# A change to a kernel

A Trainium2 kernel in Tile. Each change is traced through the code before it is run; then its result is given, and at the end why.

## The inputs

From the reference program:

~~~python
D_MODEL = 2048
BATCH = 1
SEQ = 256
DEPTH = 1
PLE_DIM = 256
N_HEADS = 16
HEAD_DIM = 128
D_ATTN = N_HEADS * HEAD_DIM
D_RNN = ((4 * D_MODEL // 3 + 255) // 256) * 256
N_RNN_BLOCKS = 16
RNN_BLOCK = D_RNN // N_RNN_BLOCKS
CONV_WIDTH = 4
LRU_C = 8.0
D_FF = ((8 * D_MODEL + 3 * 256 - 1) // (3 * 256)) * 256
Q_BLOCK = 128
EPS = 1e-6
IN_WIDTHS = (D_RNN, D_RNN, D_ATTN, D_ATTN, D_ATTN, D_MODEL, D_MODEL)
D_IN = sum(IN_WIDTHS)
IN_SPLIT_POINTS = tuple(int(v) for v in np.cumsum(IN_WIDTHS)[:-1])
DEPTH_2 = 2
D_MIX = D_MODEL
A_HEADS = 4
A_HEAD_DIM = 128
A_QK_HALF = A_HEAD_DIM // 2
D_A = A_HEADS * A_HEAD_DIM
B_HEADS = 8
B_HEAD_DIM = 128
D_B = B_HEADS * B_HEAD_DIM
DILATED_PATTERNS = ((128, 1), (512, 4), (2048, 16))
D_C = D_MIX - D_A - D_B
CONV_WIDTH_2 = 31
BLOCK = 128
N_BUCKETS = 32
MAX_DISTANCE = 2048
N_ATTN_HEADS = A_HEADS + B_HEADS
ALPHA = (2 * DEPTH_2) ** 0.25
BETA = (8 * DEPTH_2) ** -0.25
EPS_2 = 1e-5
D_IN_2 = sum(IN_SIZES)
def setup_inputs(seed=0):
    out = dict(first_inputs(seed))
    for name, value in second_inputs(seed + 1).items():
        if name != "x":
            out[name + "_2"] = value
    return out
def setup_inputs(seed=0):
    import zlib
    import numpy as np
    out = dict(_drawn_inputs(seed))
    spreads = {}
    factors = {'g_mix': 5.259,
     'b_rg_a': 8.0,
     'b_rg_x': 8.0,
     'q_gain': 8.0,
     'k_gain': 8.0,
     'g_ffn': 4.262,
     'g_ple': 27.907,
     'diff_lambda_2': 6.755,
     'diff_head_gain_2': 43.367,
     'conv_b_2': 8.0,
     'conv_ln_g_2': 41.856,
     'conv_ln_b_2': 38.124}
    for name, (base, spread) in spreads.items():
        noise = np.random.default_rng([zlib.crc32(name.encode()), seed]).standard_normal(out[name].shape)
        drawn = base * np.exp(spread * noise) if base else spread * noise
        out[name] = __import__('jax').numpy.asarray(drawn.astype(out[name].dtype))
    for name, factor in factors.items():
        out[name] = (out[name] * factor).astype(out[name].dtype)
    return out
~~~

## The kernel

This version passes the check below. Parts that the changes do not touch are left out, as marked.

~~~python
import math
from collections import deque
from contextlib import ExitStack, nullcontext
import numpy as np
import concourse.bass as bass
from concourse import mybir
from concourse._compat import with_exitstack
F32 = mybir.dt.float32
F32R = mybir.dt.float32r
AF = mybir.ActivationFunctionType
OP = mybir.AluOpType
AX = mybir.AxisListType
T = 256
D = 2048
KD = D // 128
D_RNN = 2816
KR = D_RNN // 128
RNN_BLOCK = 176
H1 = 16
D_FF = 5632
KF = D_FF // 128
EPS = 1e-6
EPS_2 = 1e-5
LRU_C = 8.0
DEPTH_2 = 2
A_H, B_H = 4, 8
TAPS = 31
ALPHA = (2 * DEPTH_2) ** 0.25
N_BUCKETS = 32
MAX_DISTANCE = 2048
NEG = -1e30
G = 8
LA = 3
WARM = 8
N_CHUNKS = 7852
NT = -(-N_CHUNKS // G)
COL_XR, COL_GR, COL_Q, COL_K, COL_V, COL_GA, COL_GB = 0, 22, 44, 60, 76, 92, 108
C2_AQ, C2_AK, C2_AV, C2_AG = 0, 4, 8, 12
C2_BQ, C2_BK, C2_BV, C2_BG = 16, 24, 32, 40
C2_CU, C2_CGLU, C2_CG = 48, 52, 56
VW = 512
VEC = {}
def _vec_layout():
    at = 0
    for name, n in (
        ("g_mix", KD), ("conv_w", 4 * KR), ("conv_b", KR), ("b_rg_a", KR), ("b_rg_x", KR),
        ("lru_lambda", KR), ("q_gain", 1), ("k_gain", 1), ("g_ffn", KD), ("g_ple", KD),
        ("head_gain0", 1), ("head_gain1", 1), ("dw0", 4 * TAPS), ("dw1", 4 * TAPS),
        ("cb0", 4), ("cb1", 4), ("clg0", 4), ("clg1", 4), ("clb0", 4), ("clb1", 4),
        ("ln0", 2 * KD), ("ln1", 2 * KD), ("lam0", 256), ("lam1", 256),
    ):
        VEC[name] = (at, n)
        at += n
    return at
NV = _vec_layout()
def rg_span(m):
    lo = (m * 128) // RNN_BLOCK * RNN_BLOCK
    hi = min(((m * 128 + 127) // RNN_BLOCK + 1) * RNN_BLOCK, D_RNN)
    return range(lo // 128, (hi - 1) // 128 + 1)
@with_exitstack
def hybrid_kernel(ctx, tc, wst, xin, pin, vec, cst, relb, onehot, out, order):
    nc = tc.nc
    V, S, PE = nc.vector, nc.scalar, nc.tensor
    fix = ctx.enter_context(tc.tile_pool(name="fix", bufs=1))
    pool = ctx.enter_context(tc.tile_pool(name="pool", bufs=1))
    wp = ctx.enter_context(tc.tile_pool(name="wp", bufs=1))
    ps = ctx.enter_context(tc.tile_pool(name="ps", bufs=1, space=bass.MemoryType.PSUM))
    dram = ctx.enter_context(tc.tile_pool(name="dram", bufs=1, space=bass.MemoryType.DRAM))
    ctx.enter_context(tc.manual_schedule(engines={mybir.EngineType.PE}))
    SETS = {AF.Ln: "natural_log_exp_and_others", AF.Exp: "natural_log_exp_and_others",
            AF.Sigmoid: "sigmoid_and_others", AF.Tanh: "sigmoid_and_others",
            AF.Silu: "silu_and_others", AF.Sqrt: "sqrt_and_others",
            AF.Gelu_apprx_tanh: "gelu_apprx_tanh_and_others"}
    epoch = {"set": None, "ins": []}
    after = mybir.DependencyInfo(mybir.DependencyClass.NoSync, mybir.DependencyReason.DATA)
    def act(o, i, func, **kw):
        if func not in SETS:
            return S.activation(o, i, func, **kw)
        if SETS[func] != epoch["set"]:
            p = S.preload_act_table_set(SETS[func]).ins
            for q in epoch["ins"]:
                tc.add_manual_dep(p, q.name, after, reason="table order")
            epoch["set"], epoch["ins"] = SETS[func], [p]
        r = S.activation(o, i, func, **kw)
        tc.add_manual_dep(r.ins, epoch["ins"][0].name, after, reason="table order")
        epoch["ins"].append(r.ins)
        return r
    uid = [0]
    def nm(s):
        uid[0] += 1
        return f"{s}_{uid[0]}"
    def ct(dt=F32, cols=256):
        return pool.tile([128, cols], dt, name=nm("c"), tag="c", bufs=95)
    def wt(cols=384):
        return pool.tile([128, cols], F32, name=nm("w"), tag="w", bufs=11)
    def st(cols=2):
        return pool.tile([128, cols], F32, name=nm("s"), tag="s", bufs=24)
    def pm(cols=256):
        return ps.tile([128, cols], F32, name=nm("pm"), tag="mm", bufs=4)
    def pa(cols=512):
        return ps.tile([128, cols], F32, name=nm("pa"), tag="at", bufs=2)
    def pst(cols=512):
        return ps.tile([128, cols], F32, name=nm("pst"), tag="st", bufs=2)
    x = fix.tile([128, KD, T], F32, name="x")
    sv = fix.tile([128, NV], F32, name="sv")
    cs = fix.tile([128, 640], F32, name="cs")
    gm = fix.tile([128, KD], F32, name="gm")
    nc.sync.dma_start(gm, vec[:, 0:KD])
    ident = cs[:, 0:128]
    negtri = cs[:, 128:256]
    maskneg = cs[:, 256:640]
    onesD = fix.tile([128, 128], F32, name="onesD")
    ones5 = fix.tile([128, 128], F32, name="ones5")
    ones1 = fix.tile([128, 128], F32, name="ones1")
    negones = fix.tile([128, 128], F32, name="negones")
    e6 = fix.tile([128, 1], F32, name="e6")
    e5 = fix.tile([128, 1], F32, name="e5")
    one = fix.tile([128, 1], F32, name="one")
    for t, val in ((onesD, 1.0 / D), (ones5, 1.0 / 512), (ones1, 1.0 / 128), (negones, -1.0),
                   (e6, EPS), (e5, EPS_2), (one, 1.0)):
        V.memset(t, val)
    eps_t = {EPS: e6, EPS_2: e5}
    def vcol(name, j=0):
        at, n = VEC[name]
        assert j < n
        return sv[:, at + j:at + j + 1]
    hi_t, lo_t = {}, {}
    state = {"prep": LA + 1}
    def prep(t):
        raw = wp.tile([128, G * 128], F32, name=nm("raw"), tag="raw", bufs=LA + 2)
        mid = G * 64 if t < 2 else 0
        if mid:
            nc.sync.dma_start(raw[:, :mid], wst[t, :, :mid])
            nc.sync.dma_start(x[:, 2 * t:2 * t + 2], xin[:, 2 * t:2 * t + 2])
        nc.sync.dma_start(raw[:, mid:], wst[t, :, mid:])
        if not mid and t < KD // 2:
            nc.sync.dma_start(x[:, 2 * t:2 * t + 2], xin[:, 2 * t:2 * t + 2])
        h = wp.tile([128, G * 128], F32R, name=nm("whi"), tag="whi", bufs=LA + 1)
        lo = wp.tile([128, G * 128], F32R, name=nm("wlo"), tag="wlo", bufs=LA + 1)
        n = 2 if t < 2 else 1
        for j in range(n):
            s = slice(j * G * 128 // n, (j + 1) * G * 128 // n)
            with tc.high_priority() if t >= KD // 2 else nullcontext():
                act(h[:, s], raw[:, s], AF.Copy)
                V.tensor_tensor(lo[:, s], raw[:, s], h[:, s].bitcast(F32), op=OP.subtract)
        hi_t[t], lo_t[t] = h, lo
    def wnext(key, kr, mc, n=1):
        i = len(order)
        t, c = divmod(i, G)
        assert c + n <= G
        while state["prep"] <= min(t + LA, NT - 1):
            prep(state["prep"])
            state["prep"] += 1
        for j in range(n):
            order.append((key, kr, mc + j))
        for old in [o for o in hi_t if o < t]:
            del hi_t[old], lo_t[old]
        s = slice(c * 128, (c + n) * 128)
        return hi_t[t][:, s], lo_t[t][:, s]
    def mm3(o, w, a, first, last):
        wh, wl = w
        ah, al = a
        PE.matmul(o, wh, ah, start=first, stop=False)
        PE.matmul(o, wh, al, start=False, stop=False)
        PE.matmul(o, wl, ah, start=False, stop=last)
    sides = deque()
    def nothing():
        pass
    def side(n=1):
        for _ in range(n):
            if sides:
                sides.popleft()()
    def flush():
        while sides:
            sides.popleft()()
    def proj(key, mc, ops, krs=None, cols=256, hooks={}, o=None):
        o = pm(cols) if o is None else o
        krs = list(krs if krs is not None else range(len(ops)))
        for j, (kr, a) in enumerate(zip(krs, ops)):
            if j in hooks:
                hooks[j]()
            mm3(o, wnext(key, kr, mc), a, j == 0, j == len(ops) - 1)
        return o
    def proj4(keys, ops, cols=256, hooks={}):
        os = [pm(cols) if j < 3 else pa(cols) for j in range(len(keys))]
        n = KD
        ws = [wnext(key, 0, mc) for key, mc in keys]
        for j in range(3):
            for o, w in zip(os, ws):
                PE.matmul(o, w[j // 2], ops[0][j % 2], start=j == 0, stop=False)
        for kr in range(1, n - 2):
            if kr in hooks:
                hooks[kr]()
            for o, (key, mc) in zip(os, keys):
                mm3(o, wnext(key, kr, mc), ops[kr], False, False)
        for o, (key, mc) in zip(os, keys):
            for kr in range(n - 2, n):
                mm3(o, wnext(key, kr, mc), ops[kr], False, kr == n - 1)
        return os
    def vproj(key, mc, ops, scale_cols, sides_between=True):
        os = [pm(512) for _ in range(2)]
        for kr, (ah, al) in enumerate(ops):
            wh, wl = wnext(key, kr, mc, 4)
            first, last = kr == 0, kr == len(ops) - 1
            for b, o in enumerate(os):
                tb = slice(b * 128, (b + 1) * 128)
                PE.matmul(o, ah[:, tb], wh, start=first, stop=False)
                PE.matmul(o, ah[:, tb], wl, start=False, stop=False)
                PE.matmul(o, al[:, tb], wh, start=False, stop=last)
            if sides_between and kr % 4 == 3:
                side()
        v = []
        for b, o in enumerate(os):
            row = []
            for j in range(2):
                t = ct()
                src = o[:, j * 256:(j + 1) * 256]
                if scale_cols is None:
                    act(t, src, AF.Copy)
                else:
                    act(t, src, AF.Copy, scale=scale_cols[:, b:b + 1])
                row += [t[:, 0:128], t[:, 128:256]]
            v.append(row)
        return v
    def split(src):
        h, lo = ct(F32R), ct(F32R)
        act(h, src, AF.Copy)
        V.tensor_tensor(lo, src, h.bitcast(F32), op=OP.subtract)
        return h, lo
    def split_g(src, gcol):
        h, lo = ct(F32R), ct(F32R)
        act(h, src, AF.Copy, scale=gcol)
        V.scalar_tensor_tensor(lo, src, gcol, h.bitcast(F32), op0=OP.mult, op1=OP.subtract)
        return h, lo
    def rsqrt(ms, eps, mk):
        y0, s = mk(), mk()
        act(y0, ms, AF.Ln, bias=eps_t[eps])
        act(y0, y0, AF.Exp, scale=-0.5)
        epoch["ins"].append(act(s, y0, AF.Square).ins)
        act(y0, y0, AF.Copy, scale=-0.5)
        V.scalar_tensor_tensor(s, ms, eps, s, op0=OP.add, op1=OP.mult)
        V.scalar_tensor_tensor(y0, s, -3.0, y0, op0=OP.add, op1=OP.mult)
        return y0
    def add_sq(acc, src, first, E=V):
        if first:
            return act(acc, src, AF.Square)
        t = ct()
        r = act(t, src, AF.Square)
        E.tensor_tensor(acc, acc, t, op=OP.add)
        return r
    def rms_scale(acc):
        p = pst()
        PE.matmul(p[:, :256], onesD, acc, start=True, stop=True)
        return rsqrt(p[:, :256], EPS, ct)
    warm = pa()
    for j in range(WARM):
        PE.matmul(warm[:, 0:128], ones5, onesD, start=True, stop=True)
    ops, acc, behind = [], ct(), []
    def first_ops(k):
        h, lo = ct(F32R), ct(F32R)
        if k % 2:
            V.tensor_scalar(h, x[:, k], gm[:, k:k + 1], None, op0=OP.mult)
        else:
            with tc.high_priority() if k == 0 else nullcontext():
                act(h, x[:, k], AF.Copy, scale=gm[:, k:k + 1])
        r = V.scalar_tensor_tensor(lo, x[:, k], gm[:, k:k + 1], h.bitcast(F32), op0=OP.mult, op1=OP.subtract)
        ops.append((h, lo))
        behind[:] = [r, add_sq(acc, x[:, k], k == 0, nc.gpsimd)]
    for t in range(LA + 1):
        prep(t)
        first_ops(2 * t)
        first_ops(2 * t + 1)
    rr = {}
    def late_loads():
        nc.sync.dma_start(sv, vec)
    def more_ops():
        k = len(ops)
        first_ops(k)
        first_ops(k + 1)
    def token_scale():
        with tc.high_priority():
            rr["R"] = rms_scale(acc)
        pc = pst()
        for b in range(2):
            PE.matmul(pc[:, 2 * b:2 * b + 2], acc[:, b * 128:(b + 1) * 128], onesD[:, 0:2], start=True, stop=True)
        rr["Rc"] = rsqrt(pc[:, 0:4:2], EPS, st)
    first4 = proj4([("w_in", COL_XR), ("w_in", COL_GR), ("w_in", COL_XR + 1), ("w_in", COL_GR + 1)], ops,
                   hooks={3: more_ops, 5: more_ops, 7: more_ops, 9: more_ops, 10: late_loads})
    for j, o in enumerate(first4):
        t = first4[j] = ct()
        with tc.high_priority():
            V.tensor_copy(t, o) if j % 2 else act(t, o, AF.Copy)
    sp = pool.tile([128, KR], F32, name="sp")
    cneg = pool.tile([128, KR], F32, name="cneg")
    cpos = pool.tile([128, KR], F32, name="cpos")
    a0 = VEC["lru_lambda"][0]
    lam = sv[:, a0:a0 + KR]
    stack = ExitStack()
    for r in behind:
        stack.enter_context(tc.issue_after(r.ins))
    qscale = pool.tile([128, 1], F32, name="qscale")
    V.tensor_scalar(qscale, vcol("q_gain"), 1.0 / math.sqrt(128.0), None, op0=OP.mult)
    act(sp, lam, AF.Abs)
    act(sp, sp, AF.Exp, scale=-1.0)
    act(sp, sp, AF.Ln, bias=one)
    V.tensor_scalar(cpos, lam, -1.0, 0.0, op0=OP.mult, op1=OP.max)
    V.tensor_tensor(sp, sp, cpos, op=OP.add)
    V.tensor_scalar(cneg, sp, -LRU_C, None, op0=OP.mult)
    V.tensor_scalar(cpos, sp, LRU_C, None, op0=OP.mult)
    nlams, gcols = [], []
    for layer in range(DEPTH_2):
        lam_init = 0.8 - 0.6 * math.exp(-0.3 * layer)
        nlam, gcol = fix.tile([128, 1], F32, name=f"nlam{layer}"), fix.tile([128, 1], F32, name=f"gcol{layer}")
# ... lines 314 to 318 left out
        act(ls, ls, AF.Exp)
        V.tensor_tensor(nlam, ls[:, 1:2], ls[:, 0:1], op=OP.subtract)
        V.tensor_scalar(nlam, nlam, -lam_init, None, op0=OP.add)
        V.tensor_scalar(gcol, vcol(f"head_gain{layer}"), 1.0 - lam_init, None, op0=OP.mult)
        nlams.append(nlam)
        gcols.append(gcol)
    stack.close()
    xc, xcs, gr, rt, it, yr = {}, {}, {}, {}, {}, {}
    def xr_job(m):
        o = first4[2 * m] if m < 2 else first5 if m == 2 else proj("w_in", COL_XR + m, ops)
        R = rr["R"]
        pad = wt(259)
        V.memset(pad[:, 0:3], 0.0)
        with tc.high_priority():
            V.tensor_tensor(pad[:, 3:259], o, R, op=OP.mult)
        c = ct()
        V.tensor_scalar(c, pad[:, 0:256], vcol("conv_w", m), vcol("conv_b", m), op0=OP.mult, op1=OP.add)
        for k in range(1, 4):
            V.scalar_tensor_tensor(c, pad[:, k:k + 256], vcol("conv_w", k * KR + m), c, op0=OP.mult, op1=OP.add)
        xc[m], xcs[m] = c, split(c)
    def gr_job(m):
        o = first4[2 * m + 1] if m < 2 else proj("w_in", COL_GR + m, ops)
        R = rr["R"]
        gr[m] = ct()
        with tc.high_priority():
            V.tensor_tensor(gr[m], o, R, op=OP.mult)
    def rg_job(m):
        span = rg_span(m)
        both = pm(512)
        for j, (key, d) in enumerate((("rg_a", rt), ("rg_x", it))):
            proj(key, m, [xcs[k] for k in span], span, o=both[:, j * 256:(j + 1) * 256])
            d[m] = ct()
        with tc.high_priority():
            for j, d in enumerate((rt, it)):
                act(d[m], both[:, j * 256:(j + 1) * 256], AF.Copy)
        for k in [k for k in xcs if all(k not in rg_span(mm) for mm in range(m + 1, KR))]:
            del xcs[k]
    at = {}
    def lru(ms):
        tt = {}
        def sig(ms):
            for m in ms:
                act(rt[m], rt[m], AF.Sigmoid, bias=vcol("b_rg_a", m))
                act(it[m], it[m], AF.Sigmoid, bias=vcol("b_rg_x", m))
        def tanh():
            for m in ms:
                tt[m] = ct()
                act(tt[m], rt[m], AF.Tanh, scale=cpos[:, m:m + 1])
                nc.gpsimd.tensor_tensor(it[m], it[m], xc.pop(m), op=OP.mult)
        def decay():
            for m in ms:
                act(rt[m], rt[m], AF.Exp, scale=cneg[:, m:m + 1])
                s = ct()
                act(s, rt[m], AF.Square)
                V.scalar_tensor_tensor(tt[m], s, 1.0, tt[m], op0=OP.add, op1=OP.mult)
        def gelu():
            for m in ms:
                act(gr[m], gr[m], AF.Gelu_apprx_tanh)
        def root():
            for m in ms:
                act(tt[m], tt[m], AF.Sqrt)
                nc.gpsimd.tensor_tensor(it[m], it[m], tt[m], op=OP.mult)
        def scan(ms):
            for m in ms:
                V.tensor_tensor_scan(tt[m], rt[m], it[m], initial=0.0, op0=OP.mult, op1=OP.add)
                V.tensor_tensor(gr[m], gr[m], tt[m], op=OP.mult)
                yr[m] = split(gr[m])
                del gr[m], rt[m], it[m], tt[m]
        h = (len(ms) + 1) // 2
        sides.extend([lambda: sig(ms[:h]), lambda: sig(ms[h:]), tanh, decay, gelu, root,
                      lambda: scan(ms[:h]), lambda: scan(ms[h:])])
    ready, batch = 0, []
    first5 = proj("w_in", COL_XR + 2, ops, hooks={8: token_scale})
    for m in range(KR):
        xr_job(m)
        side()
        gr_job(m)
        side()
        while ready < KR and rg_span(ready)[-1] <= m - min(2 if m < 4 else 1, KR - 1 - m):
            rg_job(ready)
            side()
            batch.append(ready)
            ready += 1
            if len(batch) == 4 or ready == KR:
                lru(tuple(batch))
                batch = []
    assert ready == KR
    R, Rc = rr["R"], rr["Rc"]
    nc.sync.dma_start(cs, cst[:, :640])
    gates = {}
    def gate_job(m, col):
        o = proj("w_in", col + m, ops)
        t = ct()
        with tc.high_priority():
            V.tensor_tensor(t, o, R, op=OP.mult)
        gates[m] = t
    for m in range(KD):
        gate_job(m, COL_GA)
        side()
    flush()
    for m in range(KD):
        act(gates[m], gates[m], AF.Sigmoid)
    yrl = [yr.pop(m) for m in range(KR)]
    for m in range(KD):
        o = proj("w_rnn_out", m, yrl)
        V.tensor_tensor(gates[m], o, gates[m], op=OP.mult)
    mixr = dict(gates)
    gates.clear()
    del yrl
    def head_norm(src, gcol):
        s = ct()
        act(s, src, AF.Square)
        p = pst()
        PE.matmul(p[:, :256], ones1, s, start=True, stop=True)
        return p
    def head_job(col, gcol):
        o = proj("w_in", col, ops)
        q = ct()
        with tc.high_priority():
            V.tensor_tensor(q, o, R, op=OP.mult)
        s = ct()
        act(s, q, AF.Square)
        def fin():
            p = pst()
            PE.matmul(p[:, :256], ones1, s, start=True, stop=True)
            r = rsqrt(p[:, :256], EPS, ct)
            V.scalar_tensor_tensor(q, q, gcol, r, op0=OP.mult, op1=OP.mult)
        return q, fin
    yo = {}
    def stick_stages(h, q, k, v0, v1):
        d = {}
        def s1():
            p = pa()
            PE.matmul(p[:, 0:256], k[:, 0:128], q, start=True, stop=True)
            PE.matmul(p[:, 256:384], k[:, 128:256], q[:, 128:256], start=True, stop=True)
            z, t = wt(), wt()
            V.tensor_tensor(z, p[:, :384], maskneg, op=OP.add)
            act(t, z, AF.Abs)
            act(t, t, AF.Exp, scale=-1.0)
            act(t, t, AF.Ln, bias=one)
            V.scalar_tensor_tensor(t, z, 0.0, t, op0=OP.max, op1=OP.add)
            d["z"], d["t"] = z, t
        def s2():
            p = pa()
            t, z = d["t"], d["z"]
            PE.matmul(p[:, 0:256], negtri, t[:, 0:256], start=True, stop=False)
            PE.matmul(p[:, 128:256], negones, t[:, 256:384], start=False, stop=True)
            PE.matmul(p[:, 256:384], negtri, t[:, 256:384], start=True, stop=True)
            V.tensor_tensor(z, p[:, :384], z, op=OP.add)
            act(z, z, AF.Exp)
        def s3():
            p = pa()
            w = d["z"]
            PE.matmul(p[:, 0:256], v0, w[:, 0:256], start=True, stop=False)
            PE.matmul(p[:, 128:256], v1, w[:, 256:384], start=False, stop=True)
            yo[h] = split(p[:, 0:256])
            d.clear()
        return s1, s2, s3
    def interleave(stages, urgent=False):
        n = len(stages)
        k = len(stages[0])
        def step(i):
            for j in range(k - 1, -1, -1):
                if 0 <= i - 2 * j < n:
                    with tc.high_priority() if urgent else nullcontext():
                        stages[i - 2 * j][j]()
        return [lambda i=i: step(i) for i in range(n + 2 * (k - 1))]
    for g in range(4):
        qs, ks = [], []
        late = []
        for lst, col, gc in ((qs, COL_Q, qscale), (ks, COL_K, vcol("k_gain"))):
            for j in range(4):
                q, fin = head_job(col + 4 * g + j, gc)
                lst.append(q)
                side()
                late.append(fin)
                if len(late) > 1:
                    late.pop(0)()
        v = vproj("w_in", COL_V + 4 * g, ops, Rc)
        late.pop(0)()
        flush()
        sides.extend(interleave([stick_stages(4 * g + j, qs[j], ks[j], v[0][j], v[1][j]) for j in range(4)]))
    del qs, ks, v, q, fin
    for m in range(KD):
        gate_job(m, COL_GB)
        side()
    flush()
    for m in range(KD):
        act(gates[m], gates[m], AF.Sigmoid)
    del ops
    yol = [yo.pop(h) for h in range(H1)]
    mix = []
    for m in range(KD):
        o = proj("w_attn_out", m, yol)
        V.tensor_tensor(gates[m], o, gates[m], op=OP.mult)
        V.tensor_tensor(gates[m], gates[m], mixr[m], op=OP.add)
        mix.append(split(gates[m]))
    gates.clear()
    mixr.clear()
    del yol
    ops = []
    acc = ct()
    for m in range(KD):
        o = proj("w_o", m, mix)
        V.tensor_tensor(x[:, m], o, x[:, m], op=OP.add)
        ops.append(split_g(x[:, m], vcol("g_ffn", m)))
        add_sq(acc, x[:, m], m == 0)
    del mix
    R = None
    bias = pool.tile([128, A_H + B_H, 256], F32, name="bias")
    rows = dram.tile([A_H + B_H, 384], F32, name="rows")
    scratch = dram.tile([A_H + B_H, 128, 384], F32, name="scratch")
    rel_sb = pool.tile([N_BUCKETS, A_H + B_H], F32, name="rel_sb")
    oh = pool.tile([N_BUCKETS, 384], F32, name="oh", tag="w", bufs=11)
    nc.gpsimd.dma_start(rel_sb, relb)
    nc.gpsimd.dma_start(oh, onehot)
    lc = wt()
    nc.gpsimd.dma_start(lc[:A_H + B_H], cst[:A_H + B_H, 640:1024])
    def bias_build():
        p = pa()
        PE.matmul(p[:A_H + B_H, :384], rel_sb, oh, start=True, stop=True)
        V.tensor_tensor(lc[:A_H + B_H], p[:A_H + B_H, :384], lc[:A_H + B_H], op=OP.add)
        nc.gpsimd.dma_start(rows, lc[:A_H + B_H])
        nc.gpsimd.dma_start(scratch, bass.AP(tensor=rows.tensor, offset=rows.offset,
                                             ap=[[384, A_H + B_H], [0, 128], [1, 384]]))
        nc.gpsimd.dma_start(bias, bass.AP(tensor=scratch.tensor, offset=scratch.offset + 127,
                                          ap=[[383, 128], [128 * 384, A_H + B_H], [1, 256]]))
    sides.append(bias_build)
    half = KF // 2
    for hf in range(2):
        hid = []
        for f in range(half):
            m = hf * half + f
            og = proj("w_ffn_gu", m, ops)
            ou = proj("w_ffn_gu", KF + m, ops) if R is None else None
            R = R if ou is None else rms_scale(acc)
            s = ct()
            V.tensor_tensor(s, og, R, op=OP.mult)
            act(s, s, AF.Silu)
            side()
            ou = ou or proj("w_ffn_gu", KF + m, ops)
            V.tensor_tensor(s, ou, s, op=OP.mult)
            hid.append(split(s))
        if hf:
            ops2, acc = [], ct()
            del ops
            psplit = []
            for k in range(2):
                t = ct()
                nc.gpsimd.dma_start(t, pin[:, k])
                psplit.append(split(t))
        for m in range(KD):
            o = proj("w_ffn_down", m, hid, range(hf * half, (hf + 1) * half))
# ... lines 572 to 574 left out
            if hf:
                ops2.append(split_g(x[:, m], vcol("g_ple", m)))
                add_sq(acc, x[:, m], m == 0)
        del hid
    flush()
# ... lines 580 to 582 left out
    for m in range(KD):
# ... lines 584 to 586 left out
        if m % 2:
            for j in range(2):
                pp.append(ct())
                with tc.high_priority():
                    if m % 4 == 1:
                        V.tensor_copy(pp[-1], both[:, j * 256:(j + 1) * 256])
                    else:
                        act(pp[-1], both[:, j * 256:(j + 1) * 256], AF.Copy)
    R = rms_scale(acc)
    nops = []
    for m in range(KD):
        o = proj("w_ple_gate", m, ops)
        t = ct()
        V.tensor_tensor(t, o, R, op=OP.mult)
        act(t, t, AF.Sigmoid)
        V.tensor_tensor(t, t, pp[m], op=OP.mult)
        V.tensor_tensor(x[:, m], x[:, m], t, op=OP.add)
        nops.append(split(x[:, m]))
    ops = nops
    del nops, pp, psplit
    def softmax(p, h, scale):
        s = wt()
        b = bias[:, h]
        V.scalar_tensor_tensor(s[:, 0:256], p[:, 0:256], scale, b, op0=OP.mult, op1=OP.add)
        V.scalar_tensor_tensor(s[:, 256:384], p[:, 256:384], scale, b[:, 128:256], op0=OP.mult, op1=OP.add)
        mx, l = st(), st()
        V.reduce_max(mx[:, 0:1], s[:, 0:256], axis=AX.X)
        V.reduce_max(mx[:, 1:2], s[:, 256:384], axis=AX.X)
        V.tensor_scalar(mx, mx, -1.0, None, op0=OP.mult)
        act(s[:, 0:256], s[:, 0:256], AF.Exp, bias=mx[:, 0:1], accum_out=l[:, 0:1])
        act(s[:, 256:384], s[:, 256:384], AF.Exp, bias=mx[:, 1:2], accum_out=l[:, 1:2])
        V.reciprocal(l, l)
        return s, l
    def scale_rows(s, l):
        V.tensor_scalar(s[:, 0:256], s[:, 0:256], l[:, 0:1], None, op0=OP.mult)
        V.tensor_scalar(s[:, 256:384], s[:, 256:384], l[:, 1:2], None, op0=OP.mult)
    def scores(q, k, lo, hi):
        p = pa()
        PE.matmul(p[:, 0:256], q[lo:hi, 128:256], k[lo:hi, :], start=True, stop=True)
        PE.matmul(p[:, 256:384], q[lo:hi, 0:128], k[lo:hi, 0:128], start=True, stop=True)
        return p
    def transposed(s):
        p = pa()
        PE.transpose(p[:, 0:128], s[:, 256:384], ident)
        PE.transpose(p[:, 128:256], s[:, 0:128], ident)
        PE.transpose(p[:, 256:384], s[:, 128:256], ident)
        w = wt()
        act(w, p[:, :384], AF.Copy)
        return w
    def weighted(w, v0, v1):
        p = pa()
        PE.matmul(p[:, 0:256], v0, w[:, 0:256], start=True, stop=False)
        PE.matmul(p[:, 128:256], v1, w[:, 256:384], start=False, stop=True)
        return p[:, 0:256]
    def dil_stages(h, q, k, v0, v1, res):
        d = {}
        def s1():
            d["s"], l = softmax(scores(q, k, 0, 128), A_H + h, 128.0 ** -0.5)
            scale_rows(d["s"], l)
        def s2():
            d["w"] = transposed(d.pop("s"))
        def s3():
            o = weighted(d.pop("w"), v0, v1)
            t = ct()
            V.tensor_copy(t, o)
            res[h] = t
        return s1, s2, s3
    def diff_stages(h, q, k, v0, v1, nlam, gcol, res):
        d = {}
        def s1():
            d["a"], l = softmax(scores(q, k, 0, 64), h, 64.0 ** -0.5)
            scale_rows(d["a"], l)
        def s1b():
            s, l = softmax(scores(q, k, 64, 128), h, 64.0 ** -0.5)
            a = d["a"]
            V.tensor_tensor(l, l, nlam.to_broadcast([128, 2]), op=OP.mult)
            V.scalar_tensor_tensor(a[:, 0:256], s[:, 0:256], l[:, 0:1], a[:, 0:256], op0=OP.mult, op1=OP.add)
            V.scalar_tensor_tensor(a[:, 256:384], s[:, 256:384], l[:, 1:2], a[:, 256:384], op0=OP.mult, op1=OP.add)
        def s2():
            d["w"] = transposed(d.pop("a"))
        def s3():
            o = weighted(d.pop("w"), v0, v1)
            t, s = ct(), ct()
            act(t, o, AF.Copy)
            act(s, o, AF.Square)
            d["t"], d["s"] = t, s
        def s4():
            t = d.pop("t")
            p = pst()
            PE.matmul(p[:, :256], ones1, d.pop("s"), start=True, stop=True)
            r = rsqrt(p[:, :256], EPS_2, ct)
            V.scalar_tensor_tensor(t, t, gcol, r, op0=OP.mult, op1=OP.mult)
            res[h] = t
        return s1, s1b, s2, s3, s4
    for layer in range(DEPTH_2):
        W = f"w_in_2_{layer}"
        lam_init = 0.8 - 0.6 * math.exp(-0.3 * layer)
        nlam, gcol = nlams[layer], gcols[layer]
        hp, cacc = [], []
        dq = deque()
        def folded(o):
            wgb = st()
            t = ct()
            with tc.high_priority():
                V.tensor_copy(wgb, o[:, 256:258])
                V.tensor_scalar(wgb[:, 0:1], wgb[:, 0:1], -1.0, None, op0=OP.mult)
                V.scalar_tensor_tensor(t, ln["mean"], wgb[:, 0:1], o[:, 0:256], op0=OP.mult, op1=OP.add)
            V.tensor_tensor(t, t, ln["r"], op=OP.mult)
            return t, wgb[:, 1:2]
        def glu(c, u, g):
            s = ct()
            act(s, g[0], AF.Sigmoid, **({} if g[1] is None else {"bias": g[1]}))
            pad = wt(286)
            V.memset(pad[:, 0:30], 0.0)
            if u[1] is None:
                V.tensor_tensor(pad[:, 30:286], u[0], s, op=OP.mult)
            else:
                V.scalar_tensor_tensor(pad[:, 30:286], u[0], u[1], s, op0=OP.add, op1=OP.mult)
            hp.append(pad)
            a = ct()
            cacc.append(a)
            def tap(k):
                wcol = vcol(f"dw{layer}", 4 * k + c)
                if k == 0:
                    V.tensor_scalar(a, pad[:, 0:256], wcol, vcol(f"cb{layer}", c), op0=OP.mult, op1=OP.add)
                else:
                    V.scalar_tensor_tensor(a, pad[:, k:k + 256], wcol, a, op0=OP.mult, op1=OP.add)
            for k in range(TAPS):
                dq.append(lambda k=k: tap(k))
        def bg(n):
            for _ in range(n):
                if dq:
                    dq.popleft()()
        if layer:
# ... lines 721 to 723 left out
            for c in range(4):
                if c > 1:
                    o4 += [folded(proj(W, col + c, dgs, cols=258)) for col in (C2_CU, C2_CGLU)]
                glu(c, o4[2 * c], o4[2 * c + 1])
                for m in range(4 * c, 4 * c + 4):
# ... lines 729 to 734 left out
        def plain(col):
            o = proj(W, col, ops)
            t = ct()
            with tc.high_priority():
                act(t, o, AF.Copy)
            return t
# ... lines 741 to 758 left out
        def conv_sum():
            s = ct()
            V.tensor_tensor(s, cacc[0], cacc[1], op=OP.add)
            V.tensor_tensor(s, s, cacc[2], op=OP.add)
            V.tensor_tensor(s, s, cacc[3], op=OP.add)
            cn["s"] = s
        def conv_center():
            p = pst()
            PE.matmul(p[:, :256], ones5, cn.pop("s"), start=True, stop=True)
            for c in range(4):
                V.tensor_tensor(cacc[c], cacc[c], p[:, :256], op=OP.subtract)
            q = ct()
            for c in range(4):
                add_sq(q, cacc[c], c == 0)
            cn["q"] = q
        def conv_norm():
            p = pst()
            PE.matmul(p[:, :256], ones5, cn.pop("q"), start=True, stop=True)
            r = rsqrt(p[:, :256], EPS_2, ct)
            for c in range(4):
                V.tensor_tensor(cacc[c], cacc[c], r, op=OP.mult)
# ... lines 780 to 806 left out
        def gated(key, kr, value):
            t = pre.pop(key)
            act(t, t, AF.Silu)
            V.tensor_tensor(t, value, t, op=OP.mult)
            yops.append((kr, split(t)))
# ... lines 812 to 830 left out
        last = layer == DEPTH_2 - 1
# ... lines 832 to 853 left out
        for m in range(KD):
# ... lines 855 to 858 left out
            if m == 1:
                p = pst()
                PE.matmul(p[:, :256], ones1, x[:, 0], start=True, stop=True)
                act(shift, p[:, :256], AF.Copy)
                V.tensor_tensor(x[:, 0], x[:, 0], shift, op=OP.subtract)
                centred(0)
                for j in range(1, KD):
                    V.scalar_tensor_tensor(x[:, j], x[:, j], ALPHA, shift, op0=OP.mult, op1=OP.subtract)
            V.tensor_tensor(x[:, m], x[:, m], o, op=OP.add)
            centred(m)
        sq = ct()
        act(sq, x[:, KD - 1], AF.Square)
        del yops, yo2
        ln = {}
        def stats():
            pd, pq = pst(), pst()
            PE.matmul(pd[:, 0:256], onesD, accd, start=True, stop=False)
            PE.matmul(pq[:, 0:256], onesD, accq, start=True, stop=False)
            PE.matmul(pd[:, 0:256], onesD, x[:, KD - 1], start=False, stop=True)
            PE.matmul(pq[:, 0:256], onesD, sq, start=False, stop=True)
            var, mean = ct(), ct()
            act(var, pd[:, 0:256], AF.Square)
            act(mean, pd[:, 0:256], AF.Copy)
            V.tensor_tensor(var, pq[:, 0:256], var, op=OP.subtract)
            ln["mean"], ln["r"] = mean, rsqrt(var, EPS_2, ct)
        def affine(m, E=S):
            g, b = (sv[:, lnat + 2 * m + j:lnat + 2 * m + j + 1] for j in range(2))
            if E is S:
                act(x[:, m], x[:, m], AF.Identity, bias=b, scale=g)
            else:
                E.tensor_scalar(x[:, m], x[:, m], g, b, op0=OP.mult, op1=OP.add)
        def normed(m):
            E = nc.gpsimd if m % 2 else V
            E.tensor_tensor(x[:, m], x[:, m], ln["mean"], op=OP.subtract)
            V.tensor_tensor(x[:, m], x[:, m], ln["r"], op=OP.mult)
            affine(m)
        if last:
            stats()
            P = nc.gpsimd
            def shift_by(E, lo, hi):
                E.tensor_tensor(x[:, lo:hi], x[:, lo:hi], ln["mean"].unsqueeze(1).to_broadcast([128, hi - lo, T]),
                                op=OP.subtract)
            def scale_by(E, lo, hi):
                E.tensor_tensor(x[:, lo:hi], x[:, lo:hi], ln["r"].unsqueeze(1).to_broadcast([128, hi - lo, T]), op=OP.mult)
            def store(lo, hi):
                nc.sync.dma_start(out[:, lo:hi], x[:, lo:hi])
            for lo in range(0, 12, 2):
                shift_by(V, lo, lo + 2)
            shift_by(P, 12, 14)
            shift_by(P, 14, 16)
            for m in (12, 13, 14, 15, 6, 7):
                scale_by(P, m, m + 1)
            for m in (0, 2, 4, 8, 10):
                scale_by(V, m, m + 2)
            for m in (0, 1, 12, 2, 3, 13, 4, 5, 14, 15):
                affine(m)
            for m in (8, 9, 10, 11, 6, 7):
                affine(m, V)
            store(0, 4)
            store(8, 12)
            store(12, 14)
            store(4, 6)
            store(6, 8)
            store(14, 16)
def _bucket(d):
    d = np.maximum(d, 0)
    exact = N_BUCKETS // 2
    df = np.maximum(d, 1).astype(np.float64)
    large = exact + (np.log(df / exact) / math.log(MAX_DISTANCE / exact) * (N_BUCKETS - exact)).astype(np.int64)
    return np.where(d < exact, d, np.minimum(large, N_BUCKETS - 1))
def _constants():
    c = np.zeros((128, 1024), np.float32)
    i = np.arange(128)
    c[:, 0:128] = np.eye(128)
    c[:, 128:256] = -(i[:, None] >= i[None, :]).astype(np.float32)
    m = np.where(i[:, None] < i[None, :], 0.0, NEG)
    c[:, 256:384] = m
    c[:, 512:640] = m
    t = 255 - np.arange(384)
    c[:A_H, 640:1024] = np.where(t >= 0, 0.0, NEG)
    n = (t <= 128).astype(int) + (t % 4 == 0) + (t % 16 == 0)
    c[A_H:A_H + B_H, 640:1024] = np.where((t >= 0) & (n > 0), np.log(np.maximum(n, 1)), NEG)
    oh = ((_bucket(t)[None, :] == np.arange(N_BUCKETS)[:, None]) & (t >= 0)[None, :]).astype(np.float32)
    return c, oh
def _pack_vectors(a):
    v = np.zeros((128, NV), np.float32)
    def put(name, z):
        at, n = VEC[name]
        v[:, at:at + n] = np.asarray(z).reshape(n, 128).T
# ... lines 948 to 956 left out
        at, n = VEC[f"lam{i}"]
# ... lines 958 to 976 left out
def kernel(**inputs):
# ... lines 978 to 982 left out
    def ein(name, shape):
        return nc.dram_tensor(name, shape, F32, kind="ExternalInput").ap()
# ... lines 985 to 987 left out
    out = nc.dram_tensor("out_dram", (128, KD, T), F32, kind="ExternalOutput").ap()
# ... lines 989 to 992 left out
    cst, onehot = _constants()
# ... lines 994 to 1006 left out
~~~

## The check

Each version is built for the chip and then run in the instruction-level simulator with its race detector on. The run must end, and the outputs must be finite and agree with the reference within bounds. A version can fail by a data race, a semaphore race, a deadlock, NaN or inf, wrong values, a read of memory that it has not written, or a refusal by the build. The simulator fills memory that was never written with NaN and refuses most reads of bytes that still belong to an earlier tile. Tile gives a tile its slot at its first write; tiles of one tag take their slots in the order in which the code first writes them, while other ready work may be reordered; a deadlock over slots is found when the kernel is built.

## Change 1, to the kernel above

~~~diff
--- before.py
+++ after.py
@@ -32,6 +32,7 @@
 G = 8
 LA = 3
 WARM = 8
+NW = 13
 N_CHUNKS = 7852
 NT = -(-N_CHUNKS // G)
 COL_XR, COL_GR, COL_Q, COL_K, COL_V, COL_GA, COL_GB = 0, 22, 44, 60, 76, 92, 108
@@ -90,9 +91,9 @@
         uid[0] += 1
         return f"{s}_{uid[0]}"
     def ct(dt=F32, cols=256):
-        return pool.tile([128, cols], dt, name=nm("c"), tag="c", bufs=95)
+        return pool.tile([128, cols], dt, name=nm("c"), tag="c", bufs=91)
     def wt(cols=384):
-        return pool.tile([128, cols], F32, name=nm("w"), tag="w", bufs=11)
+        return pool.tile([128, cols], F32, name=nm("w"), tag="w", bufs=NW)
     def st(cols=2):
         return pool.tile([128, cols], F32, name=nm("s"), tag="s", bufs=24)
     def pm(cols=256):
@@ -126,7 +127,7 @@
         return sv[:, at + j:at + j + 1]
     hi_t, lo_t = {}, {}
     state = {"prep": LA + 1}
-    def prep(t):
+    def prep(t, between=lambda: None):
         raw = wp.tile([128, G * 128], F32, name=nm("raw"), tag="raw", bufs=LA + 2)
         mid = G * 64 if t < 2 else 0
         if mid:
@@ -139,6 +140,8 @@
         lo = wp.tile([128, G * 128], F32R, name=nm("wlo"), tag="wlo", bufs=LA + 1)
         n = 2 if t < 2 else 1
         for j in range(n):
+            if j:
+                between()
             s = slice(j * G * 128 // n, (j + 1) * G * 128 // n)
             with tc.high_priority() if t >= KD // 2 else nullcontext():
                 act(h[:, s], raw[:, s], AF.Copy)
@@ -265,18 +268,27 @@
                 act(h, x[:, k], AF.Copy, scale=gm[:, k:k + 1])
         r = V.scalar_tensor_tensor(lo, x[:, k], gm[:, k:k + 1], h.bitcast(F32), op0=OP.mult, op1=OP.subtract)
         ops.append((h, lo))
-        behind[:] = [r, add_sq(acc, x[:, k], k == 0, nc.gpsimd)]
+        behind[:] = [r]
+    def squares(k):
+        for j in (k, k + 1):
+            behind.append(add_sq(acc, x[:, j], j == 0, nc.gpsimd))
+    def first_two(k):
+        first_ops(k)
+        first_ops(k + 1)
     for t in range(LA + 1):
-        prep(t)
-        first_ops(2 * t)
-        first_ops(2 * t + 1)
+        prep(t, lambda: first_two(2 * t))
+        if t > 1:
+            first_two(2 * t)
+        if t:
+            squares(2 * t - 2)
+    squares(2 * LA)
     rr = {}
     def late_loads():
         nc.sync.dma_start(sv, vec)
     def more_ops():
         k = len(ops)
-        first_ops(k)
-        first_ops(k + 1)
+        first_two(k)
+        squares(k)
     def token_scale():
         with tc.high_priority():
             rr["R"] = rms_scale(acc)
@@ -404,7 +416,6 @@
                 batch = []
     assert ready == KR
     R, Rc = rr["R"], rr["Rc"]
-    nc.sync.dma_start(cs, cst[:, :640])
     gates = {}
     def gate_job(m, col):
         o = proj("w_in", col + m, ops)
@@ -425,12 +436,20 @@
     mixr = dict(gates)
     gates.clear()
     del yrl
-    def head_norm(src, gcol):
-        s = ct()
-        act(s, src, AF.Square)
-        p = pst()
-        PE.matmul(p[:, :256], ones1, s, start=True, stop=True)
-        return p
+    nc.sync.dma_start(cs, cst[:, :640])
+    ones1r = fix.tile([128, 128], F32R, name="ones1r")
+    negonesr = fix.tile([128, 128], F32R, name="negonesr")
+    negtrir = fix.tile([128, 128], F32R, name="negtrir")
+    for r, f in ((ones1r, ones1), (negonesr, negones), (negtrir, negtri)):
+        act(r, f, AF.Copy)
+    def split_in_place(s, h):
+        act(h, s, AF.Copy)
+        lo = s.bitcast(F32R)
+        nc.gpsimd.tensor_tensor(lo, s, h.bitcast(F32), op=OP.subtract)
+        return h, lo
+    def sum2(o, w, a, first=True, last=True):
+        PE.matmul(o, w, a[0], start=first, stop=False)
+        PE.matmul(o, w, a[1], start=False, stop=last)
     def head_job(col, gcol):
         o = proj("w_in", col, ops)
         q = ct()
@@ -438,9 +457,10 @@
             V.tensor_tensor(q, o, R, op=OP.mult)
         s = ct()
         act(s, q, AF.Square)
+        s = split_in_place(s, ct(F32R))
         def fin():
             p = pst()
-            PE.matmul(p[:, :256], ones1, s, start=True, stop=True)
+            sum2(p[:, :256], ones1r, s)
             r = rsqrt(p[:, :256], EPS, ct)
             V.scalar_tensor_tensor(q, q, gcol, r, op0=OP.mult, op1=OP.mult)
         return q, fin
@@ -457,13 +477,12 @@
             act(t, t, AF.Exp, scale=-1.0)
             act(t, t, AF.Ln, bias=one)
             V.scalar_tensor_tensor(t, z, 0.0, t, op0=OP.max, op1=OP.add)
-            d["z"], d["t"] = z, t
+            d["z"], d["t"] = z, split_in_place(t, pool.tile([128, 384], F32R, name=nm("w"), tag="w", bufs=NW))
         def s2():
             p = pa()
             t, z = d["t"], d["z"]
-            PE.matmul(p[:, 0:256], negtri, t[:, 0:256], start=True, stop=False)
-            PE.matmul(p[:, 128:256], negones, t[:, 256:384], start=False, stop=True)
-            PE.matmul(p[:, 256:384], negtri, t[:, 256:384], start=True, stop=True)
+            sum2(p[:, 0:384], negtrir, t, last=False)
+            sum2(p[:, 128:256], negonesr, [a[:, 256:384] for a in t], first=False)
             V.tensor_tensor(z, p[:, :384], z, op=OP.add)
             act(z, z, AF.Exp)
         def s3():
@@ -529,7 +548,7 @@
     rows = dram.tile([A_H + B_H, 384], F32, name="rows")
     scratch = dram.tile([A_H + B_H, 128, 384], F32, name="scratch")
     rel_sb = pool.tile([N_BUCKETS, A_H + B_H], F32, name="rel_sb")
-    oh = pool.tile([N_BUCKETS, 384], F32, name="oh", tag="w", bufs=11)
+    oh = pool.tile([N_BUCKETS, 384], F32, name="oh", tag="w", bufs=NW)
     nc.gpsimd.dma_start(rel_sb, relb)
     nc.gpsimd.dma_start(oh, onehot)
     lc = wt()
@@ -669,11 +688,11 @@
             t, s = ct(), ct()
             act(t, o, AF.Copy)
             act(s, o, AF.Square)
-            d["t"], d["s"] = t, s
+            d["t"], d["s"] = t, split_in_place(s, ct(F32R))
         def s4():
             t = d.pop("t")
             p = pst()
-            PE.matmul(p[:, :256], ones1, d.pop("s"), start=True, stop=True)
+            sum2(p[:, :256], ones1r, d.pop("s"))
             r = rsqrt(p[:, :256], EPS_2, ct)
             V.scalar_tensor_tensor(t, t, gcol, r, op0=OP.mult, op1=OP.mult)
             res[h] = t
@@ -908,18 +927,17 @@
             shift_by(P, 14, 16)
             for m in (12, 13, 14, 15, 6, 7):
                 scale_by(P, m, m + 1)
-            for m in (0, 2, 4, 8, 10):
+            for m in (0, 2, 4, 8):
                 scale_by(V, m, m + 2)
-            for m in (0, 1, 12, 2, 3, 13, 4, 5, 14, 15):
+            affine(8, V)
+            affine(9, V)
+            scale_by(V, 10, 12)
+            for m in (10, 11, 6, 7):
+                affine(m, V)
+            for m in (12, 13, 0, 1, 14, 15, 2, 3, 4, 5):
                 affine(m)
-            for m in (8, 9, 10, 11, 6, 7):
-                affine(m, V)
-            store(0, 4)
-            store(8, 12)
-            store(12, 14)
-            store(4, 6)
-            store(6, 8)
-            store(14, 16)
+            for lo in (12, 0, 14, 8, 2, 10, 4, 6):
+                store(lo, lo + 2)
 def _bucket(d):
     d = np.maximum(d, 0)
     exact = N_BUCKETS // 2
~~~

### Trace

**Step 1. The diff, hunk by hunk.**
- `NW = 13`: new constant. Tag `c` goes from 95 to 91 slots, tag `w` from 11 to 13.
- `prep(t, between)`: runs a callback between the two half conversions when `t < 2`.
- `first_ops`, `squares`, `first_two`, start loop, `more_ops`: the squares of x come later, and `behind` is rebuilt.
- The `cs` load moves below the `w_rnn_out` loop.
- `head_norm` goes. `ones1r`, `negonesr`, `negtrir` arrive (pool `fix`, F32R), with `split_in_place` and `sum2`.
- `head_job`: one more `c` tile per head. `stick_stages`: one more `w` tile and merged sums in `pa`.
- `oh` uses `NW`. `diff_stages` s3/s4 use split squares, one more `c` tile.
- Tail: scale, affine and store order on `x` and `out`.

**Step 2. The start.** For t=0, `prep` issues the load of `x[:, 0:2]` before its conversion loop, and at j=1 calls `first_two(0)`, so x is written before it is read. The lambda runs inside the same iteration, so `t` is current. t=1 gives `first_two(2)`; t=2 and 3 call it after `prep`. Squares: t=1 does 0,1; t=2 does 2,3; t=3 does 4,5; `squares(2 * LA)` does 6,7. Then `more_ops` does 8 to 15. Index 0 comes first and writes `acc` with `first` true. The last `behind` is one Vector instruction and two squares; all are real instructions for `issue_after`. This part holds.

**Step 3. `cs`.** Does anything read `ident`, `negtri` or `maskneg` before the new load? The first printed reader is `act(r, f, AF.Copy)` for `negtrir`, written after the DMA, and Tile tracks that dependency. No stale read.

**Step 4. Split sums.** `split_in_place` writes `lo` over `s` elementwise on GpSimd after `h` is copied from `s`; all operands are SBUF, so the Trainium skill's ban on GpSimd in PSUM is respected. `sum2(p[:, 0:384], negtrir, t, last=False)` starts with `start=True`; the two `negones` products then add to columns 128:256. The skill's PSUM page says the first flag clears bits over the bank and sets them on written columns, so those later products accumulate. Output is 384 fp32, 1536 B, within one 2 KiB bank. The value is the same sum as before.

**Step 5. Space.** `c` gives back 4 × 1024 = 4096 B; `w` takes 2 × 1536 = 3072 B; the three constants take 1536 B. The growth is 512 B if 1024 B is the slot size, and hidden tiles prevent a total. Growth is small, so the sum is skipped.

**Step 6. Are 91 `c` slots enough in the RNN part?** At the GA gates: `ops` 32, `yr` 44, R 1, so 77, plus 16 gates = 93. Fourteen gates fit. Gates 14 and 15 stall and hold two of the four `mm` slots. PE goes on: `w_rnn_out` m=0..13 evacuate into gates that exist, through the two other slots. Products 14 and 15 then fill those slots. Product 15 is the last reader of `yr`, so `yr` tiles free up and gate 14 gets a slot. Tight, but it moves.

**Step 7. The head loop at g=3.** Live at the end of `vproj`: `ops` 32, `mixr` 16, R 1, `yo` of 12 heads 24, q and k 8, v 4, the last head's split square 2, `rsqrt` 2. That is 89, under 91.

**Step 8. The GB gates.** Does the same count hold here? At the start: 32 + 16 + 1 + 24 + 8 + 4 = 85. Each `gate_job` adds one `t = ct()`, then one `side()`.
- m=0: 86, then s1 of head 0 is the last reader of q0, k0: 84.
- m=3: the last q and k are released: 81.
- m=4..7: each adds a gate and a `split` of two for `yo`. The v tiles go at steps 5 and 7. m=7 touches 91, then 89.

After m=7 all eight steps are done. Live: `ops` 32, `mixr` 16, R 1, `yo` 32 = 81, and 8 gates = 89.

m=8 takes slot 90, m=9 takes slot 91. m=10 finds none.

**Step 9. Who could free a slot for gate 10?**
- `yo`: read by `proj("w_attn_out", m, yol)`, after all the GB gates on PE.
- `mixr`: read by the add after `w_attn_out`.
- R: read by every gate up to 15.
- `ops`: every `proj("w_in", col + m, ops)` reads all sixteen pairs, so each tile's last reader is the projection of m=15.
- Earlier gates: read again by the sigmoids and by the later multiply.

So the only early release is in projection 15. Can PE reach it? PE is under `manual_schedule`, so it keeps the written order. `pm()` has `bufs=4`. The accumulators of m=10, 11, 12, 13 fill all four, each released only by its `V.tensor_tensor(t, o, R, ...)`, which needs a `c` slot; gate 10 is first in the tag's order. Projection 14 has no `mm` slot, so projection 15 is never reached.

**Step 10. Check against the old constant.** With 95 slots, 95 − 81 = 14 gates fit (0..13). Only gate 14's accumulator waits, projection 15 finds a free `mm` slot, reads `ops` for the last time, and the slots come back. At least 12 gates must fit, so that m=12, 13, 14 wait in three slots and m=15 takes the fourth: 81 + 12 = 93. The count of 91 is two short. Other ready work on Scalar or Vector cannot help, since none of it ends the life of a tile listed in Step 9.

**Step 11. The rest.** In `diff_stages` the split square is the same pattern as in Step 4. In the tail, each pair of `x` is shifted, scaled, put through `affine`, then stored; pairs 6 and 7 take GpSimd scale and Vector affine, and the eight stores cover 0..15 once each. Tile orders these by overlap on `x`.

**Step 12. Forecast.** The values and operands hold. The slot cycle in the GB gates is fixed by the written order of PE, the four `mm` slots and 91 `c` slots, independent of timing. The build should find that gate 10 waits for a `c` slot that only projection 15 can release, while projection 14 waits for gate 10's accumulator slot: a deadlock over slots.

Verdict before the run: it deadlocks (chance of passing: 5 in 100).

### Result

The version deadlocked.

~~~text
DeadlockException: Deadlock detected!
Tile c_695_4388 (needed by I-4389, InstActivation from kernel.py::79) is waiting for a slot of tag 'c' of pool 'pool' (bufs=91); all of that tag's slots are held by c_100_561, c_13_126, c_14_127, c_15_130, c_16_131, c_21_147, c_22_148, c_23_151, c_24_152, c_277_1694, c_278_1695, c_279_1700, c_280_1701, c_289_1769, c_290_1770, c_291_1775, c_292_1776, c_30_168, c_31_169, c_32_172, c_33_173, c_385_2386, c_386_2387, c_387_2392, c_388_2393, c_400_2471, c_401_2472, c_402_2477, c_403_2478, c_45_235, c_46_236, c_47_239, c_48_240, c_504_3184, c_505_3188, c_506_3189, c_507_3194, c_508_3195, c_515_3235,  [cut]
Tile whi_741_4708 (needed by I-4710, InstActivation from kernel.py::79) is waiting for a slot of tag 'whi' of pool 'wp' (bufs=4); all of that tag's slots are held by whi_717_4558, whi_720_4588, whi_729_4633, whi_732_4663.
Tile pm_739_4693 (needed by I-4694, InstMatmult from kernel.py::166) is waiting for a slot of tag 'mm' of pool 'ps' (bufs=4); all of that tag's slots are held by pm_699_4403, pm_707_4471, pm_715_4543, pm_727_4618.
Tile raw_759_4867 (needed by I-4868, InstDMACopy from kernel.py::136) is waiting for a slot of tag 'raw' of pool 'wp' (bufs=5); all of that tag's slots are held by raw_740_4706, raw_743_4736, raw_748_4772, raw_751_4802, raw_756_4837.
If the tiles on a line above must be live at the same time, raise bufs= for their tag or give some of them another tag.
  line 1008, in kernel: with _tile.TileContext(nc) as tc:
~~~

## Trying a fix

The message names an Activation's first write, so it is not gate 10 of Step 9. Counting `nm()` calls, c_682 and c_694 are GA gates 0 and 1, and c_695 is the first `s` in `decay()` of rows 16 to 19. Live then: `ops` 32, R 1, `yr` of rows 0 to 15 32, `gr` 6, `rt` and `it` 12, `xc` 2, `tt` 4, gates 2: all 91. pm_699, 707, 715, 727 are gates 2 to 5, behind `s` in tag order; pm_739 is gate 6. The setter is `bufs=91`. Step 9's GB cycle is a second shortage, needing 93. `bias` stays unwritten until after `w_o`: four of its twelve rows can hold GA gates through both places, without spending the space the change reallocated. The printed holder list is cut.

~~~diff
--- before.py
+++ after.py
@@ -418,7 +418,8 @@
     R, Rc = rr["R"], rr["Rc"]
     gates = {}
+    bias = pool.tile([128, A_H + B_H, 256], F32, name="bias")
     def gate_job(m, col):
         o = proj("w_in", col + m, ops)
-        t = ct()
+        t = bias[:, m] if col == COL_GA and m < 4 else ct()
         with tc.high_priority():
             V.tensor_tensor(t, o, R, op=OP.mult)
@@ -545,5 +546,4 @@
     del mix
     R = None
-    bias = pool.tile([128, A_H + B_H, 256], F32, name="bias")
     rows = dram.tile([A_H + B_H, 384], F32, name="rows")
     scratch = dram.tile([A_H + B_H, 128, 384], F32, name="scratch")
~~~

Four GA gates leave tag `c` until `w_attn_out` has read them, so 91 slots act there as 95 did: 89 are live when c_695 asks, and GB starts from 77 standing tiles after its side steps, leaving 14 gates. The later DMA into `bias` is ordered behind the gates' readers. Space is unchanged. The risk is a hidden peak above 91 in the later layers, where `bias` is busy and the split squares add tiles. Chance of passing: 72 in 100.

The patched version was refused by the build.

~~~text
DOES NOT COMPILE: [INTERNAL_ERROR] [NCC_INLA001] Unhandled exception with message: === BIR verification failed ===
Reason: Instruction output is consumed by FP32r matmult I-6874 but is not rounded to FP32r
Instruction: I-6800
Opcode: Activation
Instruction Source: (Activation: I-6800)Source Kernel "kernel:"File "kernel.py",line 79
Output index: 0
Argument AP:
Access Pattern: [[256,128],[1,256]]
Offset: 0
Memory Location: {c_979_6799}@SB<0,93280>(128x1024)#Internal DebugInfo: <c_979_6799||[128, 256]>
[cut]
~~~

### A second try, on top of the first

The first fault is gone: scheduling finished, and the backend now refuses an operand, a fault the deadlock had hidden and Step 4 accepted. I-6800 is an Activation on line 79, the first write of c_979, an fp32 tile, and FP32r matmult I-6874 consumes that memory. A Square of that shape is `s` in `head_job`. `split_in_place` then writes the remainder over it through `s.bitcast(F32R)`, and `sum2` feeds that to the PE. The earlier unrounded writer of the same tile stays, and the verifier objects. The setter is `lo = s.bitcast(F32R)`. A repair can give `lo` a tile that only the rounded subtraction writes, as `split` does. The same slip sits in `stick_stages` and `diff_stages`; one more parameter mends all three and keeps the split sums.

~~~diff
--- before.py
+++ after.py
@@ -444,7 +444,6 @@
     for r, f in ((ones1r, ones1), (negonesr, negones), (negtrir, negtri)):
         act(r, f, AF.Copy)
-    def split_in_place(s, h):
+    def split_apart(s, h, lo):
         act(h, s, AF.Copy)
-        lo = s.bitcast(F32R)
         nc.gpsimd.tensor_tensor(lo, s, h.bitcast(F32), op=OP.subtract)
         return h, lo
@@ -459,5 +458,5 @@
         s = ct()
         act(s, q, AF.Square)
-        s = split_in_place(s, ct(F32R))
+        s = split_apart(s, ct(F32R), ct(F32R))
         def fin():
             p = pst()
@@ -479,5 +478,5 @@
             act(t, t, AF.Ln, bias=one)
             V.scalar_tensor_tensor(t, z, 0.0, t, op0=OP.max, op1=OP.add)
-            d["z"], d["t"] = z, split_in_place(t, pool.tile([128, 384], F32R, name=nm("w"), tag="w", bufs=NW))
+            d["z"], d["t"] = z, split_apart(t, *(pool.tile([128, 384], F32R, name=nm("w"), tag="w", bufs=NW) for _ in range(2)))
         def s2():
             p = pa()
@@ -689,5 +688,5 @@
             act(t, o, AF.Copy)
             act(s, o, AF.Square)
-            d["t"], d["s"] = t, split_in_place(s, ct(F32R))
+            d["t"], d["s"] = t, split_apart(s, ct(F32R), ct(F32R))
         def s4():
             t = d.pop("t")
~~~

Every tile that the new FP32r products read then has only F32R writers. Each split needs one more slot, but only until the subtraction has read its source. Tag `w` peaks near nine of 13 in the stick stages; tag `c` in the head loop stays below 91 because four gates sit in `bias`. Space does not grow. The risks are a tight hidden count in the second part's layers and another backend rule. Chance of passing: 77 in 100.

The patched version passed the check.

The pass shows that both refusals are gone; it was not run on a chip. The patch cures both and gives up only the in-place remainder. The first try ran alone and got past the deadlock. "91 slots act there as 95 did" is false at c_695: only two gates are in `bias`, so they act as 93. "because four gates sit in `bias`" is false: Step 7's 89 is below 91 without them.

## Why change 1 failed

The count decides the first fault: all 91 slots are held when the square asks, and each holder is read last by work that needs the square, by work ordered after it, or by a projection behind gates 2 to 5. Those gates come after the square in the tag's order and keep the four `mm` slots, so the PE cannot reach the projections that would free a `c` slot. The old 95 slots left three beyond the 92 that this point needs.

The second rule is the build's own, in its message: instruction output that is consumed by an FP32r matmult must be rounded to FP32r, and here the build counted the Activation that wrote the same tile earlier. A bitcast changes how later instructions read and write the tile, not the dtype in which the earlier Activation wrote it. Before the change these sums took fp32 operands, so the rule did not apply to them.

On a chip. The build stops while the instructions are being ordered, so no program exists and nothing reaches a chip.

The trace in hindsight. The forecast was right, but by the wrong place. Its kind of cause, too few `c` slots with four `mm` slots stuck, is right. Step 6 passed over the real stop: "ops 32, yr 44, R 1, so 77" is false at the start of the GA gates, where the lru batches are unfinished, and "Tight, but it moves" is false. Step 12's claim that the build finds gate 10 waiting is false: the waiting tile is written by an activation, while gates are written by `V.tensor_tensor`. The GB count of Steps 8 to 10 recounts correctly, but no run stopped there, and the patched version relieves it too.

Step 4 and Step 12's "The values and operands hold" missed the second fault: the sum is the same, but the in-place remainder shares its tile with an unrounded Square, which the build refuses. Step 11's "pairs 6 and 7" should read columns 6 and 7: columns 12 to 15 take the affine on Scalar. This does not bear on either stop.

To carry over. When the slots of a shared tag are cut, count live tiles at each loop that still drains queued side work, including the queue's half-finished tiles, not only after the queue is empty. When a tile is reused through a bitcast as an FP32r operand, check every writer of it for rounding.
